# A change to a kernel

A Trainium2 kernel in Tile. Each change is traced through the code before it is run; then its result is given, and at the end why.

## The inputs

From the reference program:

~~~python
D_MODEL = 1024
BATCH = 1
SEQ = 256
DEPTH = 1
DEC_BATCH = 1
DEC_SEQ = 1024
PAST_LEN = 256
GRID_W = 64
MIX_WIDTH = D_MODEL
CONV_WIDTH = MIX_WIDTH // 2
SSD_WIDTH = MIX_WIDTH - CONV_WIDTH
SSD_HEAD_DIM = 64
SSD_HEADS = SSD_WIDTH // SSD_HEAD_DIM
SSD_GROUPS = 2
HEADS_PER_GROUP = SSD_HEADS // SSD_GROUPS
D_STATE = 128
CHUNK = 128
KSIZE = 3
D_FF = 2816
N_MOD = 6
EPS = 1e-6
SSD_CONV_CH = SSD_WIDTH + 2 * SSD_GROUPS * D_STATE
D_IN_PROJ = 3 * CONV_WIDTH + 2 * SSD_WIDTH + 2 * SSD_GROUPS * D_STATE + 2 * SSD_HEADS
kernel_name = "hybrid_shortconv_ssd_convffn_diffusion_step"
_drawn_inputs = setup_inputs
def setup_inputs(seed: int = 0) -> dict:
    key = jax.random.key(seed)
    ks = jax.random.split(key, 32)
    f32 = jnp.float32
    nrm = lambda k, shp, s: jax.random.normal(k, shp, f32) * s
    dt0 = jnp.exp(jax.random.uniform(ks[14], (DEPTH, 2, SSD_HEADS), f32, np.log(1e-3), np.log(1e-1)))
    return {
        "x_prompt": nrm(ks[0], (BATCH, SEQ, D_MODEL), 1.0),
        "x_sample": nrm(ks[1], (DEC_BATCH, DEC_SEQ, D_MODEL), 1.0),
        "state_ssd_fwd": nrm(ks[2], (DEC_BATCH, DEPTH, SSD_HEADS, SSD_HEAD_DIM, D_STATE), 0.5),
        "state_ssd_bwd": nrm(ks[3], (DEC_BATCH, DEPTH, SSD_HEADS, SSD_HEAD_DIM, D_STATE), 0.5),
        "c": nrm(ks[4], (DEC_BATCH, D_MODEL), 1.0),
        "c_ctx": nrm(ks[5], (D_MODEL,), 1.0),
        "g_norm1": 1.0 + nrm(ks[6], (DEPTH, D_MODEL), 0.02),
        "g_norm2": 1.0 + nrm(ks[7], (DEPTH, D_MODEL), 0.02),
        "w_ada": nrm(ks[8], (DEPTH, D_MODEL, N_MOD * D_MODEL), 0.5 * D_MODEL ** -0.5),
        "b_ada": nrm(ks[9], (DEPTH, N_MOD * D_MODEL), 0.02),
        "w_in": nrm(ks[10], (DEPTH, D_MODEL, D_IN_PROJ), D_MODEL ** -0.5),
        "w_conv_short": nrm(ks[11], (DEPTH, KSIZE, CONV_WIDTH), KSIZE ** -0.5),
        "w_conv_ssd": nrm(ks[12], (DEPTH, KSIZE, SSD_CONV_CH), KSIZE ** -0.5),
        "b_conv_ssd": nrm(ks[13], (DEPTH, SSD_CONV_CH), 0.02),
        "dt_bias": jnp.log(jnp.expm1(dt0)),
        "a_log": jnp.log(jax.random.uniform(ks[15], (DEPTH, 2, SSD_HEADS), f32, 1.0, 16.0)),
        "d_skip": 1.0 + nrm(ks[16], (DEPTH, SSD_HEADS), 0.1),
        "g_ssd_norm": 1.0 + nrm(ks[17], (DEPTH, SSD_WIDTH), 0.02),
        "w_out": nrm(ks[18], (DEPTH, MIX_WIDTH, D_MODEL), MIX_WIDTH ** -0.5),
        "w_up": nrm(ks[19], (DEPTH, D_MODEL, 2 * D_FF), D_MODEL ** -0.5),
        "w_ffn_conv": nrm(ks[20], (DEPTH, KSIZE, KSIZE, 2 * D_FF), KSIZE ** -1.0),
        "b_ffn_conv": nrm(ks[21], (DEPTH, 2 * D_FF), 0.02),
        "w_down": nrm(ks[22], (DEPTH, D_FF, D_MODEL), D_FF ** -0.5),
        "g_final": 1.0 + nrm(ks[23], (D_MODEL,), 0.02),
    }
def setup_inputs(seed=0):
    import zlib
    import numpy as np
    out = dict(_drawn_inputs(seed))
    spreads = {}
    factors = {'g_norm2': 8.0, 'd_skip': 3.871, 'g_ssd_norm': 8.0, 'b_ffn_conv': 8.0, 'g_final': 2.9}
    for name, (base, spread) in spreads.items():
        noise = np.random.default_rng([zlib.crc32(name.encode()), seed]).standard_normal(out[name].shape)
        drawn = base * np.exp(spread * noise) if base else spread * noise
        out[name] = __import__('jax').numpy.asarray(drawn.astype(out[name].dtype))
    for name, factor in factors.items():
        out[name] = (out[name] * factor).astype(out[name].dtype)
    return out
~~~

## The kernel

This version passes the check below. Parts that the changes do not touch are left out, as marked.

~~~python
import numpy as np
import concourse.bass as bass
import concourse.tile as tile
from concourse import mybir
F32 = mybir.dt.float32
F32R = mybir.dt.float32r
AF = mybir.ActivationFunctionType
ALU = mybir.AluOpType
PSUM = bass.MemoryType.PSUM
DRAM = bass.MemoryType.DRAM
P = 128
D = 1024
KT = D // P
TP, TS = 256, 1024
TT = TP + TS
L = 128
NH = 8
HD = 64
N_IN = 24
# ... lines 20 to 29 stand in the diff
_SM = [("g1", 8), ("g2", 8), ("gf", 8), ("wcs", 12), ("wcx", 24), ("bcx", 8), ("dsk", 4),
       ("gsd", 4), ("wff", 44 * 9), ("bff", 44), ("bada", 48), ("cc", 16)]
def _sm_offsets():
    out, o = {}, 0
    for n, w in _SM:
# ... lines 35 to 37 left out
SMO, SMW = _sm_offsets()
class Norm:
    pass
def body(nc, tc, A):
    cnt = [0]
    def T(pool, shape, tag, bufs, dt=F32):
# ... lines 44 to 49 stand in the diff
        g.__exit__(None, None, None)
    act = nc.scalar.activation
    V = nc.vector
    dma = nc.sync.dma_start
    def tt(out, a, b, op, eng=None):
        (eng or V).tensor_tensor(out=out, in0=a, in1=b, op=op)
    def stt(out, a, s, b, op0, op1):
        V.scalar_tensor_tensor(out=out, in0=a, scalar=s, in1=b, op0=op0, op1=op1)
    def ts(out, a, s1, s2, op0, op1):
        V.tensor_scalar(out=out, in0=a, scalar1=s1, scalar2=s2, op0=op0, op1=op1)
    g_dr, dr = open_pool("dr", space=DRAM)
    g_con, con = open_pool("con")
    g_wst, wst = open_pool("wst")
    sm = T(con, [P, SMW], "sm", 1)
    wff0, wff1 = SMO["wff"]
    dma(sm[:, wff1:], A["sm"][:, wff1:])
    dma(sm[:, 0:wff0], A["sm"][:, 0:wff0])
    def smv(n):
        a, b = SMO[n]
        return sm[:, a:b]
# ... lines 70 to 75 left out
    ones = T(con, [P, P], "ones", 1)
    V.memset(ones, 1.0)
    epsc = T(con, [P, 1], "epsc", 1)
    V.memset(epsc, EPS)
    arow = T(con, [40, 1], "arow", 1)
    act(arow, rows[:, 0:1], AF.Exp)
    ts(arow, arow, -1.0, None, ALU.mult, ALU.bypass)
    sc = T(con, [P, KT, 32], "sc", 1)
    V.memset(sc, 0.0)
# ... lines 85 to 93 stand in the diff
    def pacc():
        return T(ps, [P, 1024], "acc", 2)
    def pst():
        return T(ps, [P, 512], "yp", 1)
    def psa():
        return T(ps, [P, 512], "sa", 3)
    def wload(src, lo_eng, raw=None):
        if raw is None:
            raw = T(wst, [P, KT, P], "raw", 2)
        dma(raw, src)
        hi = T(wst, [P, KT, P], "whi", 3, F32R)
        act(hi, raw, AF.Copy)
# ... lines 106 to 120 stand in the diff
        pt = [psa(), psa()]
        for k in range(KT):
            w = wt()
            dma(w, A["w_ada"][k * P:(k + 1) * P, (cc - 2) * 1024:(cc - 1) * 1024])
            q = 32 * (k % 4)
            for i in range(2):
                nc.tensor.matmul(pt[i][q:q + 32, :], sc[:, k, :], w[:, i * 512:(i + 1) * 512],
                                 start=k < 4, stop=k >= 4, skip_group_check=True,
                                 tile_position=(0, q))
        for i in range(2):
            s = T(cv, [P, 1024], "cv", 4)
            act(s[:, 0:512], pt[i], AF.Copy)
            tp = psa()
            for b in range(4):
                nc.tensor.transpose(tp[:, b * P:(b + 1) * P], s[:, b * P:(b + 1) * P], ident)
            b0 = cc * 8 + i * 4
            V.tensor_reduce(out=mod[:, b0:b0 + 4, :],
                            in_=tp.rearrange("p (b g v) -> p b v g", b=4, g=4)[:, :, 0:2, :],
                            axis=mybir.AxisListType.X, op=ALU.add)
            tt(mod[:, b0:b0 + 4, :], mod[:, b0:b0 + 4, :],
               smv("bada")[:, b0:b0 + 4].unsqueeze(2).broadcast_to([P, 4, 2]), ALU.add)
# ... lines 142 to 144 left out
    def col(blk, k, v):
        return mod[:, blk * 8 + k, v:v + 1]
    def after(a, b):
        tc.add_manual_dep(a.ins, b.ins.name, mybir.DependencyInfo(
            mybir.DependencyClass.NoSync, mybir.DependencyReason.DATA), reason="table order")
    def lnexp_table(prev):
        t = nc.scalar.preload_act_table_set("natural_log_exp_and_others")
        after(t, prev)
        return t
    def rstd(out, acc_ap, n, psf, width, prev, behind=None):
        tab = lnexp_table(prev)
        for a in range(0, n, 512):
            b = min(n, a + 512)
            pp = psf()
            mm = nc.tensor.matmul(pp[:, 0:b - a], ones, acc_ap[:, a:b], start=True, stop=True)
            if behind is not None:
                after(mm, behind)
            ln = act(out[:, a:b], pp[:, 0:b - a], AF.Ln, scale=1.0 / width, bias=epsc)
            after(ln, tab)
        return act(out, out, AF.Exp, scale=-0.5)
    xT = A["xT"]
# ... lines 166 to 177 left out
    xs = [T(nrm, [P, TS], "x", 8) for _ in range(KT)]
    pr_s = [psa(), psa()]
    for k in range(KT):
        dma(xs[k], xT[:, k, TP:TT])
        q = T(cv, [P, TS], "cv", 4)
        sq = act(q, xs[k], AF.Square)
# ... lines 184 to 190 left out
    tab = lnexp_table(sq)
    rp = T(cv, [P, TP], "cv", 4)
    rs = T(cv, [P, TS], "cv", 4)
    for r, a, b, src in ((rp, 0, TP, pr_p[:, 0:TP]), (rs, 0, 512, pr_s[0]), (rs, 512, TS, pr_s[1])):
        after(act(r[:, a:b], src, AF.Ln, scale=1.0 / D, bias=epsc), tab)
        act(r[:, a:b], r[:, a:b], AF.Exp, scale=-0.5)
    for q in range(2):
        tt(xp[q], xp[q], rp.unsqueeze(1).broadcast_to([P, 4, TP]), ALU.mult)
    wdt = T(sd, [P, 640], "toks", 1)[:, 0:KT * 32].rearrange("p (k r) -> p k r", r=32)
    dma(wdt, A["w_dt"])
    hp_hi = [T(sd, [P, 4, TP], "bc", 4, F32R) for _ in range(2)]
    hp_lo = [T(sd, [P, 4, TP], "bc", 4, F32R) for _ in range(2)]
    hs_hi, hs_lo = [], []
# ... lines 204 to 216 stand in the diff
        tp = pst()
        for b in range(2):
            nc.tensor.transpose(tp[:, b * P:(b + 1) * P], s[:, b * P:(b + 1) * P], ident)
        V.tensor_reduce(out=modv[:, 0:2, k],
                        in_=tp[:, 0:2 * P].rearrange("p (b g v) -> p b v g", b=2, g=4)[:, :, 0:2, :],
                        axis=mybir.AxisListType.X, op=ALU.add)
        tt(modv[:, 0:2, k], modv[:, 0:2, k], badav[:, 0:2, k].unsqueeze(2).broadcast_to([P, 2, 2]),
# ... lines 224 to 233 left out
    pps = []
    pd_s = [psa(), psa()]
    ada_block(0)
    for k in range(KT):
        raw = T(wst, [P, N_LOOP, P], "raw", 2)
        dma(raw, A["w_l"][k])
        wh = T(wst, [P, N_LOOP, P], "whi", 3, F32R)
        act(wh, raw, AF.Copy)
        wl = T(wst, [P, N_LOOP, P], "wlo", 3, F32R)
# ... lines 243 to 247 left out
        hi = T(hsp, [P, TS], "h", 16, F32R)
        act(hi, x, AF.Identity, scale=aff[:, 0, k, 1:2], bias=col(0, k, 1))
        ts(x, x, aff[:, 0, k, 1:2], col(0, k, 1), ALU.mult, ALU.add)
        lo = T(hsp, [P, TS], "h", 16, F32R)
# ... lines 252 to 254 left out
        if k == 0:
            pps = [[pp[:, 0:512], pp[:, 512:1024]] for pp in (pacc(), pacc())]
        for t, pp in enumerate(pps):
# ... lines 258 to 270 left out
    for name, t0, n, v in (("p", 0, TP, 0), ("s", TP, TS, 1)):
        s = S()
        s.name, s.t0, s.T, s.v, s.nc, s.n = name, t0, n, v, n // L, 0
        s.chunks = [(a, min(a + 512, n)) for a in range(0, n, 512)]
        s.csd = T(dr, [2, 2, 4, n], f"csd{name}", 1)
        s.sbd = T(dr, [s.nc, P, 512], f"sbd{name}", 1)
# ... lines 277 to 282 stand in the diff
        s.n += 1
        wh, wl = wload(A["w_in"][m], lo_eng, T(nrm, [P, KT, P], "x", 8) if s.name == "p" else None)
        pp = psa() if s.name == "p" and s.n <= 2 else pacc()
        outs = []
        for a, b in s.chunks:
            outs.append((pp[:, a:b], (lambda k, a=a, b=b: s.hi(k)[:, a:b]),
                         (lambda k, a=a, b=b: s.lo(k)[:, a:b])))
        ends = mm3(outs, wh, wl, KT)
        mid_mm[0] = ends[KT // 2 - 1]
# ... lines 292 to 296 left out
    def xbc(s, i, out, lo_eng):
        w = [smv("wcx")[:, i * 3 + t:i * 3 + t + 1] for t in range(3)]
        b = smv("bcx")[:, i:i + 1]
        if s.name == "s" and i < N_LOOP:
# ... lines 301 to 306 left out
            stt(out[:, 511:TS - 1], u[1], w[2], out[:, 511:TS - 1], ALU.mult, ALU.add)
        else:
            pp = proj(s, 16 + i, lo_eng)
            act(out, pp, AF.Identity, scale=w[1], bias=b)
            conv1d_sb(out, pp, w, s.T)
        if s.name == "s":
            act(out, out, AF.Silu)
# ... lines 314 to 321 stand in the diff
        p1 = proj(s, j, lo_eng)
        u = T(cv, [P, n], "cv", 4)
        act(u, p1, AF.Copy)
        yield
        p2 = proj(s, 8 + j, lo_eng)
        tt(u, p2, u, ALU.mult)
        v = T(cv, [P, n], "cv", 4)
        act(v, u, AF.Copy, scale=w[1])
# ... lines 330 to 333 left out
        hi = T(cv, [P, n], "xl", 2, F32R)
        act(hi, v, AF.Copy)
        lo = T(cv, [P, n], "xl", 2, F32R)
# ... lines 337 to 354 left out
        tab = lnexp_table(vi)
# ... lines 356 to 364 left out
        act(w, lw, AF.Exp, scale=-1.0)
# ... lines 366 to 393 left out
    def dttok(s, v, e2, ce):
        s.tok = T(sd, [P, s.nc, 2, 40], f"tok{s.name}", 1)
        for c0 in range(0, s.nc, 4):
            cn = min(4, s.nc - c0)
            tp = psa()
            for c in range(cn):
                for i, src in enumerate((v, e2)):
                    o = (c * 2 + i) * 40
                    mm = nc.tensor.transpose(tp[:, o:o + 40], src[:, (c0 + c) * L:(c0 + c + 1) * L],
# ... lines 403 to 415 left out
    sw = [None]
    def tok_major(s, c, want_raw, r0):
        cl = slice(c * L, (c + 1) * L)
        xt = psa()
        for j in range(4):
            nc.tensor.transpose(xt[:, j * P:(j + 1) * P], s.X[j][:, cl], ident)
        bt = psa()
        for g in range(2):
# ... lines 424 to 435 stand in the diff
        ad = psa()
        for g in range(2):
            nc.tensor.matmul(ad[:, g * 256:(g + 1) * 256], btok[:, g, :],
                             xd[:, g * 256:(g + 1) * 256], start=True, stop=True)
        new = T(sw[0], [P, 512], tag, 3 if tag == "sb" else 3)
        if st is None:
            act(new, ad, AF.Copy)
# ... lines 443 to 447 left out
    def ssd_pass1(s):
        st = [None]
        def step(c):
            if st[0] is not None:
                dma(s.sbd[c], st[0])
            if c > 0 or s.name == "p":
                btok, xd, _ = tok_major(s, c, False, 32)
                st[0] = state_step(s, c, st[0], btok, xd, 32, "sb")
            if c == 0 and s.name == "p":
                dma(A["o_stb"], st[0])
        if s.name == "s":
            st[0] = T(sw[0], [P, 512], "sb", 3)
            dma(st[0], A["st"][:, 1])
        return [lambda c=c: step(c) for c in range(s.nc - 1, -1, -1)]
    def ssd_pass2(s, fill):
# ... lines 463 to 501 left out
        def output(u, g, behind):
            wm, csb = u.wm[g]
            if g == 0:
                u.yp = T(ps, [P, 4, L], "yp", 1)
            for hh in range(4):
                h = 4 * g + hh
                o = u.yp[64 * (h % 2):64 * (h % 2) + 64, h // 2, :]
                mms = [(u.xtok, wm[:, hh, :])]
                if u.sf is not None:
                    mms.append((u.sf, csb[:, hh, :]))
                if u.sb is not None:
                    mms.append((u.sb, csb[:, 4 + hh, :]))
                for i, (lt, rr) in enumerate(mms):
                    mm = nc.tensor.matmul(o, lt[:, h * HD:(h + 1) * HD], rr, start=i == 0,
                                          stop=i == len(mms) - 1, tile_position=(0, 64 * (h % 2)))
                    if behind is not None and hh == i == 0:
                        after(mm, behind)
            for j in range(2 * g, 2 * g + 2):
                stt(s.X[j][:, u.cl], s.X[j][:, u.cl], smv("dsk")[:, j:j + 1], u.yp[:, j, :],
                    ALU.mult, ALU.add)
        u = front(0)
        us = [(u, 0), (u, 1)]
# ... lines 524 to 530 stand in the diff
                us.append((u, i % 2))
                prep(*us[-1])
        if s.name == "p":
            dma(A["o_stf"], sf[0])
    PV, PG = nc.vector, nc.gpsimd
    SP.hi = lambda k: hp_hi[k // 4][:, k % 4]
    SP.lo = lambda k: hp_lo[k // 4][:, k % 4]
    xall = T(xy, [P, 4, TP], "xp", 1)
    bcall = T(sd, [P, 4, TP], "bcp", 1)
    SP.X = [xall[:, i] for i in range(4)]
    bcp = [bcall[:, i] for i in range(4)]
# ... lines 542 to 548 stand in the diff
    for i in range(8):
        xbc(SP, i, (SP.X + bcp)[i], PG if i % 3 else PV)
        if i == 5:
            pd_p = [psa()]
            dtmm(pd_p, range(KT), lambda k: xp[k // 4][:, k % 4], TP)
# ... lines 554 to 559 stand in the diff
            dts = dtstage(SP, d4_p, silu)
    for j in range(4):
        for _ in outa(SP, j, PG):
# ... lines 563 to 791 stand in the diff
            dma(raw, A["w_down"][off:off + nj * P * P].rearrange("(p j c) -> p j c", p=P, j=nj))
            wh = T(ff, [P, 4, P], "dhi", 2, F32R)[:, 0:nj]
# ... lines 794 to 810 stand in the diff
        j0 = sum(GROUPS[:gi])
        assert 2 * nj <= KT
        ws = []
        for m in range(0, KT, 2):
            raw = T(wst, [P, KT, P], "raw", 2)
            for i in range(2):
                off = (j0 * KT + (m + i) * nj) * P * P
                dma(raw[:, i * nj:(i + 1) * nj],
                    A["w_down"][off:off + nj * P * P].rearrange("(p j c) -> p j c", p=P, j=nj))
            if m < 6:
                wh = T(wst, [P, KT, P], "whi", 3, F32R)
                wl = T(wst, [P, KT, P], "wlo", 3, F32R)
                act(wh[:, 0:2 * nj], raw[:, 0:2 * nj], AF.Copy)
                tt(wl[:, 0:2 * nj], raw[:, 0:2 * nj], wh[:, 0:2 * nj].bitcast(F32), ALU.subtract, PG)
                ws += [(wh[:, i * nj:(i + 1) * nj], wl[:, i * nj:(i + 1) * nj]) for i in range(2)]
# ... lines 826 to 849 stand in the diff
                else:
                    tt(qs[0], qs[0], q, ALU.add)
            tab = None if last else lnexp_table(sq)
# ... lines 853 to 859 stand in the diff
            act(r, r, AF.Exp, scale=-0.5)
            for k in range(KT):
                if k in us:
# ... lines 863 to 884 stand in the diff
            left = list(range(0 if gi else N_BOUND, KT))
            def some(slot):
                if prev is not None:
                    todo = KT if gi else KT - N_BOUND
                    n = -((late - todo) * max(slot - 1, 0) // (2 * nj - 1))
                    if slot == 2 * nj:
# ... lines 891 to 893 left out
            for i in range(nj):
                cur.append(up_pair(blk, gi, j0 + i, hh, lambda: some(2 * i + 1)))
                some(2 * i + 2)
                if gi >= 1 and steps:
                    steps.pop(0)()
            prev = cur
        assert not steps
        if blk == 0:
# ... lines 902 to 908 stand in the diff
    a = {k: np.ascontiguousarray(np.asarray(v)) for k, v in inp.items()}
    f = np.float32
    def chan(v):
        return v.reshape(-1, P).T
    x = np.concatenate([a["x_prompt"][0], a["x_sample"][0]], axis=0)
    out = {"xT": x.T.reshape(KT, P, TT).transpose(1, 0, 2)}
# ... lines 915 to 926 left out
    blocks, j0 = [], 0
    for nj in GROUPS:
# ... lines 929 to 931 left out
    sm = {
# ... lines 933 to 968 left out
    arrays, A = {}, {}
    for n, v in lay.items():
        arrays[f"in_{n}"] = v
        A[n] = nc.dram_tensor(f"in_{n}", v.shape, mybir.dt.from_np(v.dtype), kind="ExternalInput").ap()
    for n, shape in _OUT:
        A[n] = nc.dram_tensor(f"out_{n}", shape, F32, kind="ExternalOutput").ap()
# ... lines 975 to 981 left out
~~~

## The check

Each version is built for the chip and then run in the instruction-level simulator with its race detector on. The run must end, and the outputs must be finite and agree with the reference within bounds. A version can fail by a data race, a semaphore race, a deadlock, NaN or inf, wrong values, a read of memory that it has not written, or a refusal by the build. The simulator fills memory that was never written with NaN and refuses most reads of bytes that still belong to an earlier tile. Tile gives a tile its slot at its first write; tiles of one tag take their slots in the order in which the code first writes them, while other ready work may be reordered; a deadlock over slots is found when the kernel is built.

## Change 1, to the kernel above

~~~diff
--- before.py
+++ after.py
@@ -20,10 +20,9 @@
 N_FF = 22
 GW = 64
 EPS = 1e-6
-TA = TP + 7 * GW
-TB = TT - TA
-OA = TP + 6 * GW
-OB = TT - OA
+HB = TS // 2
+O1 = HB - GW
+O2 = HB + GW
 GROUPS = [4, 4, 4, 4, 3, 3]
 N_LOOP = 2
 N_BOUND = 4
@@ -44,6 +43,8 @@
         cnt[0] += 1
         return pool.tile(list(shape), dt, tag=tag, bufs=bufs, name=f"{tag}_{cnt[0]}")
     def open_pool(name, side="left", **kw):
+        if "space" not in kw:
+            kw["reuse_waits"] = "tile"
         g = tc.tile_pool(name=name, bufs=1, side=side, **kw)
         return g, g.__enter__()
     def close_pool(g):
@@ -85,9 +86,9 @@
     act(sc[:, :, 0:2], smv("cc").rearrange("p (k v) -> p k v", v=2), AF.Silu)
     mod = T(con, [P, 48, 2], "mod", 1)
     aff = T(con, [P, 2, KT, 2], "aff", 1)
+    g_xy, xy = open_pool("xy", side="right")
+    g_cv, cv = open_pool("cv", side="right")
     g_hs, hsp = open_pool("hsp", side="right")
-    g_cv, cv = open_pool("cv", side="right")
-    g_xy, xy = open_pool("xy", side="right")
     g_sd, sd = open_pool("sd")
     g_nrm, nrm = open_pool("nrm")
     g_ps, ps = open_pool("ps1", space=PSUM)
@@ -106,15 +107,16 @@
         lo = T(wst, [P, KT, P], "wlo", 3, F32R)
         tt(lo, raw, hi.bitcast(F32), ALU.subtract, lo_eng)
         return hi, lo
-    def mm3(outs, wh, wl, n):
+    def mm3(outs, wh, wl, ks):
         mms = []
-        for k in range(n):
+        ks = list(range(ks)) if isinstance(ks, int) else ks
+        for k in ks:
             for o, rh, rl in outs:
-                nc.tensor.matmul(o, wh[:, k, :], rh(k), start=k == 0, stop=False)
+                nc.tensor.matmul(o, wh[:, k, :], rh(k), start=k == ks[0], stop=False)
             for o, rh, rl in outs:
                 nc.tensor.matmul(o, wh[:, k, :], rl(k), start=False, stop=False)
             for o, rh, rl in outs:
-                mm = nc.tensor.matmul(o, wl[:, k, :], rh(k), start=False, stop=k == n - 1)
+                mm = nc.tensor.matmul(o, wl[:, k, :], rh(k), start=False, stop=k == ks[-1])
             mms.append(mm)
         return mms
     def ada(cc, wt):
@@ -204,13 +206,13 @@
     modv = mod.rearrange("p (b k) v -> p b k v", k=KT)
     badav = smv("bada").rearrange("p (b k) -> p b k", k=KT)
     def ada_block(k):
-        wa = [T(xy, [P, 4, 2 * P], "xs", 4) for _ in range(2)]
+        wa = T(xy, [P, 2, 4, 2 * P], "xs", 2)
         for i in range(2):
-            dma(wa[i], A["w_ad1"][k, i])
+            dma(wa[:, i], A["w_ad1"][k, i])
         pm = psa()
         for j in range(KT):
             q = 32 * (j % 4)
-            nc.tensor.matmul(pm[q:q + 32, 0:2 * P], sc[:, j, :], wa[j // 4][:, j % 4, :],
+            nc.tensor.matmul(pm[q:q + 32, 0:2 * P], sc[:, j, :], wa[:, j // 4, j % 4, :],
                              start=j < 4, stop=j >= 4, skip_group_check=True, tile_position=(0, q))
         s = T(cv, [P, 2 * P], "cv", 4)
         act(s, pm[:, 0:2 * P], AF.Copy)
@@ -277,6 +279,7 @@
         sets.append(s)
     SP, SS = sets
     oad = T(dr, [4, 2, P, TT], "oad", 1)
+    yd = T(dr, [4, 2, P, TT], "yd", 1)
     zd = T(dr, [4, P, TT], "zd", 1)
     last_mm, mid_mm = [], [None]
     def proj(s, m, lo_eng):
@@ -314,8 +317,8 @@
     def zproj(s, j, lo_eng):
         pp = proj(s, 12 + j, lo_eng)
         z = T(cv, [P, s.T], "xl", 2)
-        act(z, pp, AF.Copy)
-        nc.scalar.dma_start(zd[j, :, s.t0:s.t0 + s.T], z)
+        s.zact = act(z, pp, AF.Silu)
+        dma(zd[j, :, s.t0:s.t0 + s.T], z)
     def outa(s, j, lo_eng):
         n = s.T
         w = [smv("wcs")[:, j * 3 + t:j * 3 + t + 1] for t in range(3)]
@@ -424,12 +427,12 @@
             nc.tensor.transpose(bt[:, g * P:(g + 1) * P], s.B[g][:, cl], ident)
         btok = T(sw[0], [P, 2, P], "btok", 2)
         act(btok.rearrange("p g n -> p (g n)"), bt[:, 0:256], AF.Copy)
-        xd = T(sw[0], [P, 512], "xd", 4)
+        xd = T(sw[0], [P, 512], "xd", 3)
         tt(xd.rearrange("p (h q) -> p h q", q=HD), xt.rearrange("p (h q) -> p h q", q=HD),
            s.tok[:, c, 1, r0:r0 + 8].unsqueeze(2).broadcast_to([P, NH, HD]), ALU.mult)
         xtok = None
         if want_raw:
-            xtok = T(sw[0], [P, 512], "xd", 4)
+            xtok = T(sw[0], [P, 512], "xd", 3)
             act(xtok, xt, AF.Copy)
         return btok, xd, xtok
     def state_step(s, c, st, btok, xd, r0, tag):
@@ -524,7 +527,7 @@
         for g in range(2):
             prep(u, g)
         for i in range(2 * s.nc):
-            output(*us[i], fill(s, i))
+            output(*us[i], fill(i))
             if i + 2 < 2 * s.nc:
                 if i % 2 == 0:
                     u = front(i // 2 + 1)
@@ -542,7 +545,8 @@
     SP.B, SP.C = bcp[0:2], bcp[2:4]
     SS.hi = lambda k: hs_hi[k]
     SS.lo = lambda k: hs_lo[k]
-    SS.X = [T(xy, [P, TS], "xs", 4) for _ in range(4)]
+    xpair = [T(xy, [P, 2, TS], "xs", 2) for _ in range(2)]
+    SS.X = [xpair[i // 2][:, i % 2] for i in range(4)]
     d4_s = dtcopy(SS, pd_s)
     for i in range(N_LOOP):
         xbc(SS, i, SS.X[i], PG)
@@ -554,6 +558,8 @@
             d4_p = dtcopy(SP, pd_p)
     act(xall, xall, AF.Silu)
     silu = act(bcall, bcall, AF.Silu)
+    def ada_s(cc):
+        ada(cc, lambda: T(nrm, [P, 1024], "x", 8))
     for j in range(4):
         zproj(SP, j, PG if j % 2 else PV)
         if j == 0:
@@ -563,229 +569,351 @@
             pass
         if j == 0:
             dttok(SP, *dts)
-    dts = dtstage(SS, d4_s, silu)
+        if j in (1, 3):
+            ada_s(2 + j // 2)
+    dts = dtstage(SS, d4_s, SP.zact)
     bcs = [T(sd, [P, TS], "bc", 4) for _ in range(4)]
     SS.B, SS.C = bcs[0:2], bcs[2:4]
     for i in range(N_LOOP, 8):
         xbc(SS, i, (SS.X + bcs)[i], PV)
         if i == 4:
             dttok(SS, *dts)
-        if i >= 4:
-            ada(i - 2, lambda: T(nrm, [P, 1024], "x", 8))
+        if i in (3, 5):
+            ada_s(4 + i // 5)
     make_aff(1, 4, "g2")
     close_pool(g_nrm)
     g_sw, sw[0] = open_pool("sw")
-    mask = sm[:, wff0:wff0 + 2 * L].rearrange("p (a l) -> p a l", a=2)
+    dma(sm[:, wff0:wff1], A["sm"][:, wff0:wff1])
+    mask = T(sw[0], [P, 2, L], "mask", 1)
     dma(mask, A["cst"][:, 168:168 + 256].rearrange("p (a l) -> p a l", a=2))
     SP.mask = SS.mask = mask
     def fillers():
+        for j in range(3):
+            yield from outa(SS, j, PG)
+            if j == 1:
+                for i in range(4):
+                    zproj(SS, i, PG)
+                    yield
+        yield from outa(SS, 3, PG)
+    filler = fillers()
+    def project():
+        next(filler, None)
+        return mid_mm[0]
+    for step in ssd_pass1(SP):
+        step()
+    ssd_pass2(SP, lambda i: project())
+    def gate_p():
+        z = T(cv, [P, 4, TP], "cv", 4)
+        dma(z, zd[:, :, 0:TP].rearrange("j p t -> p j t"))
+        tt(xall, xall, z, ALU.mult)
+        sq = act(z, xall, AF.Square)
+        tt(z[:, 0:2], z[:, 0:2], z[:, 2:4], ALU.add)
+        tab = lnexp_table(sq)
+        pp = pst()
+        for i in range(2):
+            mm = nc.tensor.matmul(pp[:, 0:TP], ones, z[:, i], start=i == 0, stop=i == 1)
+            if i == 0:
+                after(mm, last_mm[-1])
+        r = T(cv, [P, TP], "cv", 4)
+        after(act(r, pp[:, 0:TP], AF.Ln, scale=1.0 / 512, bias=epsc), tab)
+        act(r, r, AF.Exp, scale=-0.5)
         for j in range(4):
-            zproj(SS, j, PG)
+            stt(xall[:, j], xall[:, j], smv("gsd")[:, j:j + 1], r, ALU.mult, ALU.mult)
+        hi = T(cv, [P, 4, TP], "xl", 2, F32R)
+        act(hi, xall, AF.Copy)
+        lo = T(cv, [P, 4, TP], "xl", 2, F32R)
+        tt(lo, xall, hi.bitcast(F32), ALU.subtract)
+        for i, src in enumerate((hi, lo)):
+            dma(yd[:, i, :, 0:TP].rearrange("j p t -> p j t"), src.bitcast(F32))
+    steps = ssd_pass1(SS)
+    for i, step in enumerate(steps):
+        step()
+        if i % 2 == 1:
+            project()
+        if i == 1:
+            gate_p()
+    ph = Norm()
+    def open_prompt():
+        close_pool(g_hs)
+        close_pool(g_cv)
+        ph.g_mx, ph.mx = open_pool("mx", side="right")
+        ph.g_pf, ph.pf = open_pool("pf", side="right")
+    def split_wout(m):
+        return wload(A["w_out"][m], PG)
+    KS = [4, 5, 6, 7, 0, 1, 2, 3]
+    def load_mix(dst, t0, n, behind=None):
+        out = {}
+        for k in KS:
+            src = oad[k - 4] if k >= 4 else yd[k]
+            if n == TP:
+                t = T(dst, [P, 2, TP], "mx", 16, F32R)
+                dma(t.bitcast(F32), src[:, :, t0:t0 + n].rearrange("i p t -> p i t"))
+                out[k] = t[:, 0], t[:, 1]
+            else:
+                out[k] = []
+                for i in range(2):
+                    t = T(dst, [P, n], "mx", 16, F32R)
+                    dma(t.bitcast(F32), src[i, :, t0:t0 + n])
+                    out[k].append(t)
+        return out
+    def prompt_steps():
+        pf = ph.pf
+        mix = load_mix(ph.mx, 0, TP)
+        x1 = [T(pf, [P, 4, TP], "x1p", 2) for _ in range(2)]
+        for q in range(2):
+            dma(x1[q], xT[:, 4 * q:4 * q + 4, 0:TP])
+        xv = [x1[m // 4][:, m % 4] for m in range(KT)]
+        def pair_psum():
+            t = pacc()
+            return t[:, 0:TP], t[:, 512:512 + TP]
+        for m in range(KT):
+            if m % 2 == 0:
+                pps = pair_psum()
+            wh, wl = split_wout(m)
+            pp = pps[m % 2]
+            last_mm.append(mm3([(pp, lambda k: mix[k][0], lambda k: mix[k][1])], wh, wl, KS)[-1])
+            stt(xv[m], pp, col(2, m, 0), xv[m], ALU.mult, ALU.add)
             yield
+        def stats():
+            acc = T(pf, [P, 4, TP], "cg", 2)
+            q = T(pf, [P, 4, TP], "cg", 2)
+            act(acc, x1[0], AF.Square)
+            sq = act(q, x1[1], AF.Square)
+            tt(acc, acc, q, ALU.add)
+            tt(acc[:, 0:2], acc[:, 0:2], acc[:, 2:4], ALU.add)
+            tab = lnexp_table(sq)
+            pp = psa()
+            for i in range(2):
+                nc.tensor.matmul(pp[:, 0:TP], ones, acc[:, i], start=i == 0, stop=i == 1)
+            r = T(pf, [P, TP], "nr", 1)
+            after(act(r, pp[:, 0:TP], AF.Ln, scale=1.0 / D, bias=epsc), tab)
+            act(r, r, AF.Exp, scale=-0.5)
+            return r
+        r = stats()
+        h2 = []
+        for k in range(KT):
+            t = T(pf, [P, TP], "nq", 2)
+            tt(t, xv[k], r, ALU.mult)
+            hl = T(ph.mx, [P, 2, TP], "mx", 16, F32R)
+            act(hl[:, 0], t, AF.Identity, scale=aff[:, 1, k, 0:1], bias=col(3, k, 0))
+            ts(t, t, aff[:, 1, k, 0:1], col(3, k, 0), ALU.mult, ALU.add)
+            tt(hl[:, 1], t, hl[:, 0].bitcast(F32), ALU.subtract)
+            h2.append(hl)
+        yield
+        def up(m, pp, out):
+            wh, wl = wload(A["w_up"][m], PG)
+            last_mm.append(mm3([(pp, lambda k: h2[k][:, 0], lambda k: h2[k][:, 1])], wh, wl, KT)[-1])
+            w = [smv("wff")[:, m * 9 + t:m * 9 + t + 1] for t in range(9)]
+            act(out, pp, AF.Identity, scale=w[4], bias=smv("bff")[:, m:m + 1])
+            stt(out[:, 1:], pp[:, :TP - 1], w[3], out[:, 1:], ALU.mult, ALU.add)
+            stt(out[:, :TP - 1], pp[:, 1:], w[5], out[:, :TP - 1], ALU.mult, ALU.add)
+        def down(gi, g, m):
+            nj = GROUPS[gi]
+            j0 = sum(GROUPS[:gi])
+            raw = T(wst, [P, KT, P], "raw", 2)
+            for i in range(2):
+                off = (j0 * KT + (m + i) * nj) * P * P
+                dma(raw[:, i * nj:(i + 1) * nj],
+                    A["w_down"][off:off + nj * P * P].rearrange("(p j c) -> p j c", p=P, j=nj))
+            wh = T(wst, [P, KT, P], "whi", 3, F32R)
+            act(wh[:, 0:2 * nj], raw[:, 0:2 * nj], AF.Copy)
+            wl = T(wst, [P, KT, P], "wlo", 3, F32R)
+            tt(wl[:, 0:2 * nj], raw[:, 0:2 * nj], wh[:, 0:2 * nj].bitcast(F32), ALU.subtract, PG)
+            pps = pair_psum()
+            for i in range(2):
+                mm = mm3([(pps[i], lambda k: g[0][:, k], lambda k: g[1][:, k])],
+                         wh[:, i * nj:(i + 1) * nj], wl[:, i * nj:(i + 1) * nj], nj)
+                last_mm.append(mm[-1])
+                stt(xv[m + i], pps[i], col(5, m + i, 0), xv[m + i], ALU.mult, ALU.add)
+        prev = None
+        for gi, nj in enumerate(GROUPS):
+            j0 = sum(GROUPS[:gi])
+            cg = T(pf, [P, 4, TP], "cg", 2)
+            cu = T(pf, [P, 4, TP], "cu", 1)
+            for i in range(nj):
+                pps = pair_psum()
+                up(j0 + i, pps[0], cg[:, i])
+                up(N_FF + j0 + i, pps[1], cu[:, i])
+                yield
+                if prev is not None:
+                    down(gi - 1, prev, 2 * i)
+                    if i == nj - 1 and nj < 4:
+                        down(gi - 1, prev, 6)
+                    yield
+            a, b = cg[:, 0:nj], cu[:, 0:nj]
+            lnexp_table(act(a, a, AF.Silu))
+            tt(a, a, b, ALU.mult)
+            hi, lo = [T(pf, [P, 4, TP], "gp", 4, F32R)[:, 0:nj] for _ in range(2)]
+            act(hi, a, AF.Copy)
+            tt(lo, a, hi.bitcast(F32), ALU.subtract, PG)
+            prev = hi, lo
+        for m in range(0, KT, 2):
+            down(len(GROUPS) - 1, prev, m)
+            yield
+        r = stats()
+        for k in range(KT):
+            t = T(pf, [P, TP], "nq", 2)
+            stt(t, xv[k], smv("gf")[:, k:k + 1], r, ALU.mult, ALU.mult)
+            dma(A["o_y"][k, :, 0:TP], t)
+        yield
+    def gate_chunk(c):
+        pf = ph.pf
+        cl = slice(c * L, (c + 1) * L)
+        tl = slice(TP + c * L, TP + (c + 1) * L)
+        z = T(pf, [P, 4, L], "gz", 2)
+        dma(z, zd[:, :, tl].rearrange("j p t -> p j t"))
+        u = T(pf, [P, 4, L], "gu", 2, F32R)
+        uf = u.bitcast(F32)
+        for q in range(2):
+            tt(uf[:, 2 * q:2 * q + 2], xpair[q][:, :, cl], z[:, 2 * q:2 * q + 2], ALU.mult)
+        act(z, uf, AF.Square)
+        tt(z[:, 0:2], z[:, 0:2], z[:, 2:4], ALU.add)
+        pp = psa()
+        for i in range(2):
+            mm = nc.tensor.matmul(pp[:, 0:L], ones, z[:, i], start=i == 0, stop=i == 1)
+            if i == 0:
+                after(mm, last_mm[-1])
+        r = T(pf, [P, L], "gr", 1)
+        act(r, pp[:, 0:L], AF.Ln, scale=1.0 / 512, bias=epsc)
+        act(r, r, AF.Exp, scale=-0.5)
         for j in range(4):
-            yield from outa(SS, j, PG)
-    filler = fillers()
-    def fill(s, i):
-        if i % 2 == 0 if s.name == "p" else i % 3 != 2:
-            next(filler, None)
-            return mid_mm[0]
+            stt(uf[:, j], uf[:, j], smv("gsd")[:, j:j + 1], r, ALU.mult, ALU.mult)
+        hi = T(pf, [P, 4, L], "gh", 1, F32R)
+        act(hi, uf, AF.Copy)
+        tt(u, uf, hi.bitcast(F32), ALU.subtract)
+        for i, src in enumerate((hi, u)):
+            dma(yd[:, i, :, tl].rearrange("j p t -> p j t"), src.bitcast(F32))
+    N_PROJ = 8
+    more = [None]
+    def fill_s(i):
+        if i < N_PROJ:
+            return project()
+        if i == N_PROJ:
+            for _ in filler:
+                pass
+            open_prompt()
+            more[0] = prompt_steps()
+        else:
+            gate_chunk(i - N_PROJ - 1)
+        for _ in range(N_FILL):
+            next(more[0], None)
         return last_mm[-1]
-    for step in ssd_pass1(SS) + ssd_pass1(SP):
-        step()
-    ssd_pass2(SP, fill)
-    ssd_pass2(SS, fill)
-    for _ in filler:
-        pass
+    N_FILL = 5
+    ssd_pass2(SS, fill_s)
+    gate_chunk(7)
     close_pool(g_sw)
     close_pool(g_sd)
-    g_ya, ya = open_pool("ya")
-    g_yb, yb = open_pool("yb")
-    g_gt, gt_ = open_pool("gt")
-    mya = [[T(ya, [P, TA], "ya", 8, F32R) for _ in range(2)] for _ in range(4)]
-    myb = [[T(yb, [P, OB], "yb", 8, F32R) for _ in range(2)] for _ in range(4)]
-    def gate(s, behind):
-        n = s.T
-        acc = T(gt_, [P, n], "gq", 3)
-        for j in range(4):
-            z = T(gt_, [P, n], "gz", 2)
-            dma(z, zd[j, :, s.t0:s.t0 + n])
-            act(z, z, AF.Silu)
-            tt(s.X[j], s.X[j], z, ALU.mult)
-            if j == 0:
-                act(acc, s.X[j], AF.Square)
-            else:
-                q = T(gt_, [P, n], "gq", 3)
-                sq = act(q, s.X[j], AF.Square)
-                tt(acc, acc, q, ALU.add)
-        r = T(gt_, [P, n], "gq", 3)
-        rstd(r, acc, n, pst, 512, sq, behind)
-        for j in range(4):
-            y = s.X[j]
-            stt(y, y, smv("gsd")[:, j:j + 1], r, ALU.mult, ALU.mult)
-            parts = [(0, n, mya, s.t0)] if s.name == "p" else \
-                [(0, TA - TP, mya, TP), (TA - TP, TS, myb, 0)]
-            for a, b, dst, o in parts:
-                hi = dst[j][0][:, o:o + b - a]
-                act(hi, y[:, a:b], AF.Copy)
-                tt(dst[j][1][:, o:o + b - a], y[:, a:b], hi.bitcast(F32), ALU.subtract)
-    with tc.high_priority():
-        gate(SP, last_mm[-5])
-        gate(SS, last_mm[-3])
-    close_pool(g_xy)
-    close_pool(g_gt)
-    close_pool(g_cv)
-    close_pool(g_hs)
+    mix1 = load_mix(ph.mx, TP, HB)
+    g_xb, xb = open_pool("xb")
+    x1p = [T(xy, [P, 2, TS], "xs", 2) for _ in range(2)] + [T(xb, [P, 2, TS], "xs", 2) for _ in range(2)]
+    for q in range(4):
+        dma(x1p[q], xT[:, 2 * q:2 * q + 2, TP:TT])
+    x1 = [x1p[m // 2][:, m % 2] for m in range(KT)]
+    g_m2, mx2 = open_pool("mx2")
+    mix2 = load_mix(mx2, TP + HB, HB)
+    for _ in more[0]:
+        pass
+    close_pool(ph.g_pf)
     close_pool(g_ps)
     g_ps, ps = open_pool("ps2", space=PSUM)
-    g_oa, oa = open_pool("oa")
-    g_x1, x1p = open_pool("x1")
-    g_nt, nt = open_pool("nt")
-    g_ob, ob = open_pool("ob", side="right")
-    moa = [[T(oa, [P, TA], "oa", 8, F32R) for _ in range(2)] for _ in range(4)]
-    for j in range(4):
-        for i in range(2):
-            dma(moa[j][i].bitcast(F32), oad[j, i, :, 0:TA])
-    x1 = [T(x1p, [P, TT], "x1", 8) for _ in range(KT)]
-    for k in range(KT):
-        dma(x1[k], xT[:, k, :])
-    mob = [[T(ob, [P, TB], "ob", 8, F32R) for _ in range(2)] for _ in range(4)]
-    for j in range(4):
-        for i in range(2):
-            dma(mob[j][i].bitcast(F32), oad[j, i, :, TA:TT])
-    def pacc2():
-        return T(ps, [P, 1024], "acc", 3)
+    g_nt, nt = open_pool("nt", side="right")
+    def pac():
+        return T(ps, [P, 512], "acc", 5)
     def pdn():
-        return T(ps, [P, 512], "dn", 2)
-    mixa = mya + moa
-    mixb = myb + mob
-    PARTS_A = [(0, 0, TP, 0), (512, TP, TA, 1)]
-    PARTS_B = [(256, 0, 256, 1), (512, 256, TB, 1)]
-    def wout(src, parts, t0):
+        return T(ps, [P, 512], "dn", 3)
+    def wout(mix, a):
         for m in range(KT):
-            wh, wl = wload(A["w_out"][m], PV)
-            pp = pacc2()
-            outs = []
-            for c, a, b, v in parts:
-                outs.append((pp[:, c:c + b - a],
-                             (lambda k, a=a, b=b: src[k][0][:, a:b]),
-                             (lambda k, a=a, b=b: src[k][1][:, a:b])))
-            mm3(outs, wh, wl, KT)
-            for c, a, b, v in parts:
-                xx = x1[m][:, t0 + a:t0 + b]
-                stt(xx, pp[:, c:c + b - a], col(2, m, v), xx, ALU.mult, ALU.add)
+            wh, wl = split_wout(m)
+            pp = pac()
+            mm3([(pp, lambda k: mix[k][0], lambda k: mix[k][1])], wh, wl, KS)
+            xx = x1[m][:, a:a + HB]
+            stt(xx, pp, col(2, m, 1), xx, ALU.mult, ALU.add)
     def stat_steps(t0, n, st):
         def step(k):
             x = x1[k][:, t0:t0 + n]
             if k == 0:
-                st.acc = T(nt, [P, TA], "nacc", 1)[:, 0:n]
+                st.acc = T(nt, [P, O2], "nacc", 1)[:, 0:n]
                 act(st.acc, x, AF.Square)
             else:
-                q = T(nt, [P, TA], "nq", 2)[:, 0:n]
+                q = T(nt, [P, O2], "nq", 2)[:, 0:n]
                 st.sq = act(q, x, AF.Square)
                 tt(st.acc, st.acc, q, ALU.add)
         def fin():
-            st.r = T(nt, [P, TA], "nr", 1)[:, 0:n]
+            st.r = T(nt, [P, O2], "nr", 1)[:, 0:n]
             rstd(st.r, st.acc, n, pdn, D, st.sq)
         return [lambda k=k: step(k) for k in range(KT)] + [fin]
-    def norm2_steps(t0, n, parts, alloc, done):
+    def norm2_steps(a, pool, h2):
         st = Norm()
         def step(k):
-            t = T(nt, [P, TA], "nq", 2)[:, 0:n]
-            tt(t, x1[k][:, t0:t0 + n], st.r, ALU.mult)
-            hi, lo = alloc(k, 0), alloc(k, 1)
-            for c, a, b, v in parts:
-                act(hi[:, a:b], t[:, a:b], AF.Identity, scale=aff[:, 1, k, v:v + 1], bias=col(3, k, v))
-                ts(t[:, a:b], t[:, a:b], aff[:, 1, k, v:v + 1], col(3, k, v), ALU.mult, ALU.add)
+            t = T(nt, [P, O2], "nq", 2)[:, 0:HB]
+            tt(t, x1[k][:, a:a + HB], st.r, ALU.mult)
+            hi, lo = [T(pool, [P, HB], "mx", 16, F32R) for _ in range(2)]
+            act(hi, t, AF.Identity, scale=aff[:, 1, k, 1:2], bias=col(3, k, 1))
+            ts(t, t, aff[:, 1, k, 1:2], col(3, k, 1), ALU.mult, ALU.add)
             tt(lo, t, hi.bitcast(F32), ALU.subtract)
-            done(k, hi, lo)
-        return stat_steps(t0, n, st) + [lambda k=k: step(k) for k in range(KT)]
-    wout(mixa, PARTS_A, 0)
-    h2 = {}
-    def alloc_a(k, i):
-        return T(ya, [P, TA], "ya", 8, F32R) if k < 4 else T(oa, [P, TA], "oa", 8, F32R)
-    for f in norm2_steps(0, TA, PARTS_A, alloc_a, lambda k, hi, lo: h2.__setitem__(k, (hi, lo))):
+            h2.append((hi, lo))
+        return stat_steps(a, HB, st) + [lambda k=k: step(k) for k in range(KT)]
+    h2 = [[], []]
+    wout(mix1, 0)
+    for f in norm2_steps(0, ph.mx, h2[0]):
         f()
-    wout(mixb, PARTS_B, TA)
-    close_pool(g_ob)
-    dma(sm[:, wff0:wff1], A["sm"][:, wff0:wff1])
+    wout(mix2, HB)
     g_ff, ff = open_pool("ff")
-    h2d = T(dr, [KT, 2, P, TB], "h2d", 1)
     ptd = T(dr, [2 * N_FF, P, 2 * GW], "ptd", 1)
-    def norm2_b_steps():
-        def alloc(k, i):
-            return T(nt, [P, TB], "nh", 2, F32R)
-        def done(k, hi, lo):
-            dma(h2d[k, 0], hi.bitcast(F32))
-            dma(h2d[k, 1], lo.bitcast(F32))
-        return norm2_steps(TA, TB, [(0, 0, TB, 1)], alloc, done)
-    def up(blk, m, h2s):
+    NOS = [O1, O2]
+    TOS = [0, O1]
+    def up(blk, m, h):
         wh, wl = wload(A["w_up"][m], PG)
-        pp = pacc2()
-        parts = PARTS_A if blk == 0 else PARTS_B
-        outs = []
-        for c, a, b, v in parts:
-            outs.append((pp[:, c:c + b - a], (lambda k, a=a, b=b: h2s[k][0][:, a:b]),
-                         (lambda k, a=a, b=b: h2s[k][1][:, a:b])))
-        mm3(outs, wh, wl, KT)
+        pp = pac()
+        mm3([(pp, lambda k: h[k][0], lambda k: h[k][1])], wh, wl, KT)
         w = [smv("wff")[:, m * 9 + t:m * 9 + t + 1] for t in range(9)]
         bias = smv("bff")[:, m:m + 1]
-        cc = T(ff, [P, 768], "cc", 4)
+        cc = T(ff, [P, O2], "cc", 4)
         def tap(o, u, t):
             stt(o, u, w[t], o, ALU.mult, ALU.add)
+        u = pp.rearrange("p (r c) -> p r c", c=GW)
+        o = cc.rearrange("p (r c) -> p r c", c=GW)
         if blk == 0:
-            up_, op_ = pp[:, 0:TP], cc[:, 0:TP]
-            act(op_, up_, AF.Identity, scale=w[4], bias=bias)
-            u = pp[:, 512:960].rearrange("p (r c) -> p r c", c=GW)
-            o = cc[:, TP:768].rearrange("p (r c) -> p r c", c=GW)
-            act(o[:, 0:7], u, AF.Identity, scale=w[4], bias=bias)
-            act(o[:, 7], u[:, 6], AF.Identity, scale=w[1], bias=bias)
-            tap(o[:, 1:7], u[:, 0:6], 1)
-            tap(o[:, 1:8, 1:], u[:, 0:7, :GW - 1], 0)
-            tap(o[:, 1:8, :GW - 1], u[:, 0:7, 1:], 2)
-            tap(o[:, 0:7, 1:], u[:, :, :GW - 1], 3)
-            tap(o[:, 0:7, :GW - 1], u[:, :, 1:], 5)
-            tap(o[:, 0:6, 1:], u[:, 1:7, :GW - 1], 6)
-            tap(o[:, 0:6], u[:, 1:7], 7)
-            tap(o[:, 0:6, :GW - 1], u[:, 1:7, 1:], 8)
-            tap(op_[:, 1:], up_[:, :TP - 1], 3)
-            tap(op_[:, :TP - 1], up_[:, 1:], 5)
-            dma(ptd[m], cc[:, OA:768])
+            act(o[:, 0:8], u, AF.Identity, scale=w[4], bias=bias)
+            act(o[:, 8], u[:, 7], AF.Identity, scale=w[1], bias=bias)
+            tap(o[:, 1:8], u[:, 0:7], 1)
+            tap(o[:, 1:9, 1:], u[:, :, :GW - 1], 0)
+            tap(o[:, 1:9, :GW - 1], u[:, :, 1:], 2)
+            tap(o[:, 0:8, 1:], u[:, :, :GW - 1], 3)
+            tap(o[:, 0:8, :GW - 1], u[:, :, 1:], 5)
+            tap(o[:, 0:7, 1:], u[:, 1:8, :GW - 1], 6)
+            tap(o[:, 0:7], u[:, 1:8], 7)
+            tap(o[:, 0:7, :GW - 1], u[:, 1:8, 1:], 8)
+            dma(ptd[m], cc[:, O1:O2])
         else:
-            u = pp[:, 256:832].rearrange("p (r c) -> p r c", c=GW)
-            o = cc[:, 0:OB].rearrange("p (r c) -> p r c", c=GW)
             dma(cc[:, 0:2 * GW], ptd[m])
-            act(o[:, 2:10], u[:, 1:9], AF.Identity, scale=w[4], bias=bias)
+            act(o[:, 2:9], u[:, 1:8], AF.Identity, scale=w[4], bias=bias)
             tap(o[:, 1], u[:, 0], 4)
-            tap(o[:, 2:10, 1:], u[:, 0:8, :GW - 1], 0)
-            tap(o[:, 2:10], u[:, 0:8], 1)
-            tap(o[:, 2:10, :GW - 1], u[:, 0:8, 1:], 2)
-            tap(o[:, 1:10, 1:], u[:, :, :GW - 1], 3)
-            tap(o[:, 1:10, :GW - 1], u[:, :, 1:], 5)
-            tap(o[:, 0:9, 1:], u[:, :, :GW - 1], 6)
-            tap(o[:, 0:9], u, 7)
-            tap(o[:, 0:9, :GW - 1], u[:, :, 1:], 8)
+            tap(o[:, 2:9, 1:], u[:, 0:7, :GW - 1], 0)
+            tap(o[:, 2:9], u[:, 0:7], 1)
+            tap(o[:, 2:9, :GW - 1], u[:, 0:7, 1:], 2)
+            tap(o[:, 1:9, 1:], u[:, :, :GW - 1], 3)
+            tap(o[:, 1:9, :GW - 1], u[:, :, 1:], 5)
+            tap(o[:, 0:8, 1:], u[:, :, :GW - 1], 6)
+            tap(o[:, 0:8], u, 7)
+            tap(o[:, 0:8, :GW - 1], u[:, :, 1:], 8)
         return cc
-    NO = OA
-    assert OA == OB == 640
-    def up_pair(blk, gi, j, h2s, between):
-        cg = up(blk, j, h2s)
+    def up_pair(blk, gi, j, h, between):
+        n = NOS[blk]
+        cg = up(blk, j, h)
         between()
-        cu = up(blk, N_FF + j, h2s)
-        g = cg[:, 0:NO]
+        cu = up(blk, N_FF + j, h)
+        g = cg[:, 0:n]
         act(g, g, AF.Silu)
-        tt(g, g, cu[:, 0:NO], ALU.mult, PG if blk == 1 and gi == 0 else PV)
-        if gi % 2 == 0:
-            hi, lo = [T(yb, [P, NO], "yb", 8, F32R) for _ in range(2)]
-        else:
-            hi, lo = [T(ff, [P, NO], "g2", 8, F32R) for _ in range(2)]
+        tt(g, g, cu[:, 0:n], ALU.mult, PG if blk == 1 and gi == 0 else PV)
+        hi, lo = [T(ff, [P, O2], "g", 16, F32R)[:, 0:n] for _ in range(2)]
         act(hi, g, AF.Copy)
         tt(lo, g, hi.bitcast(F32), ALU.subtract, PG)
         return hi, lo
-    DPARTS = [[(0, TP, 0), (TP, NO, 1)], [(0, 320, 1), (320, NO, 1)]]
+    DPARTS = [[(0, O1)], [(0, 320), (320, O2)]]
     def down(blk, gi, gs, ms):
         nj = GROUPS[gi]
         j0 = sum(GROUPS[:gi])
-        t0 = 0 if blk == 0 else OA
         for m in ms:
             raw = T(ff, [P, 4, P], "draw", 2)[:, 0:nj]
             off = (j0 * KT + m * nj) * P * P
@@ -794,17 +922,17 @@
             act(wh, raw, AF.Copy)
             wl = T(ff, [P, 4, P], "dlo", 2, F32R)[:, 0:nj]
             tt(wl, raw, wh.bitcast(F32), ALU.subtract, PG)
-            for a, b, v in DPARTS[blk]:
+            for a, b in DPARTS[blk]:
                 o = pdn()[:, 0:b - a]
                 mm3([(o, (lambda k: gs[k][0][:, a:b]), (lambda k: gs[k][1][:, a:b]))], wh, wl, nj)
-                xx = x1[m][:, t0 + a:t0 + b]
-                stt(xx, o, col(5, m, v), xx, ALU.mult, ALU.add)
+                xx = x1[m][:, TOS[blk] + a:TOS[blk] + b]
+                stt(xx, o, col(5, m, 1), xx, ALU.mult, ALU.add)
     def final_steps(t0, n):
         st = Norm()
         def step(k):
-            t = T(nt, [P, TA], "nq", 2)[:, 0:n]
+            t = T(nt, [P, O2], "nq", 2)[:, 0:n]
             stt(t, x1[k][:, t0:t0 + n], smv("gf")[:, k:k + 1], st.r, ALU.mult, ALU.mult)
-            dma(A["o_y"][k, :, t0:t0 + n], t)
+            dma(A["o_y"][k, :, TP + t0:TP + t0 + n], t)
         return stat_steps(t0, n, st) + [lambda k=k: step(k) for k in range(KT)]
     def down_last(gi, gs):
         nj = GROUPS[gi]
@@ -826,24 +954,24 @@
             else:
                 for i in range(2):
                     r = raw[:, i * nj:(i + 1) * nj]
-                    wh = T(ya, [P, nj, P], "ya", 8, F32R)
+                    wh = T(mx2, [P, nj, P], "mx", 16, F32R)
                     act(wh, r, AF.Copy)
-                    wl = T(oa, [P, nj, P], "oa", 8, F32R)
+                    wl = T(mx2, [P, nj, P], "mx", 16, F32R)
                     tt(wl, r, wh.bitcast(F32), ALU.subtract, PG)
                     ws.append((wh, wl))
-        for a, b in ((0, 384), (384, NO)):
-            last = b == NO
-            t0, n = OA + a, b - a
+        for a, b in ((0, 320), (320, O2)):
+            last = b == O2
+            t0, n = O1 + a, b - a
             qs, us = [], {}
             for m in range(KT):
-                pp = pacc2()[:, 0:n]
+                pp = pac()[:, 0:n]
                 mm3([(pp, (lambda k: gs[k][0][:, a:b]), (lambda k: gs[k][1][:, a:b]))], *ws[m], nj)
                 xx = x1[m][:, t0:t0 + n]
                 stt(xx, pp, col(5, m, 1), xx, ALU.mult, ALU.add)
-                q = T(oa, [P, TA], "oa", 8)[:, 0:n]
+                q = T(mx2, [P, HB], "mx", 16)[:, 0:n]
                 sq = act(q, xx, AF.Square)
                 if not last or m in (2, 6):
-                    us[m] = T(ya, [P, TA], "ya", 8)[:, 0:n] if last else T(yb, [P, NO], "yb", 8)[:, 0:n]
+                    us[m] = T(ph.mx, [P, HB], "mx", 16)[:, 0:n]
                     act(us[m], xx, AF.Copy, scale=smv("gf")[:, m:m + 1])
                 if m == 0 or m >= 6:
                     qs.append(q)
@@ -853,7 +981,7 @@
             pr = pdn()[:, 0:n]
             for i, q in enumerate(qs):
                 nc.tensor.matmul(pr, ones, q, start=i == 0, stop=i == len(qs) - 1)
-            r = T(nt, [P, TA], "nr", 1)[:, 0:n]
+            r = T(nt, [P, O2], "nr", 1)[:, 0:n]
             ln = act(r, pr, AF.Ln, scale=1.0 / D, bias=epsc)
             if tab is not None:
                 after(ln, tab)
@@ -863,22 +991,14 @@
                     t = us[k]
                     tt(t, t, r, ALU.mult, PG)
                 else:
-                    t = T(yb, [P, NO], "yb", 8)[:, 0:n]
+                    t = T(ph.mx, [P, HB], "mx", 16)[:, 0:n]
                     stt(t, x1[k][:, t0:t0 + n], smv("gf")[:, k:k + 1], r, ALU.mult, ALU.mult)
-                (nc.scalar if last and k % 2 else nc.sync).dma_start(A["o_y"][k, :, t0:t0 + n], t)
+                (nc.scalar if last and k % 2 else nc.sync).dma_start(
+                    A["o_y"][k, :, TP + t0:TP + t0 + n], t)
     prev = None
     for blk in range(2):
-        steps = norm2_b_steps() if blk == 0 else final_steps(0, OA)
-        if blk == 0:
-            hh = [h2[k] for k in range(KT)]
-        else:
-            hh = []
-            for k in range(KT):
-                pr = [T(ya, [P, TA], "ya", 8, F32R) if k < 4 else T(oa, [P, TA], "oa", 8, F32R)
-                      for _ in range(2)]
-                for i in range(2):
-                    dma(pr[i][:, 0:TB].bitcast(F32), h2d[k, i])
-                hh.append(pr)
+        steps = norm2_steps(HB, mx2, h2[1]) if blk == 0 else final_steps(0, O1)
+        hh = h2[blk]
         for gi, nj in enumerate(GROUPS):
             cur, j0 = [], sum(GROUPS[:gi])
             late = 4 if blk == 1 and gi == len(GROUPS) - 1 else 1
@@ -902,7 +1022,7 @@
             down(blk, len(GROUPS) - 1, prev, range(N_BOUND))
         else:
             down_last(len(GROUPS) - 1, prev)
-    for g in (g_ff, g_nt, g_x1, g_oa, g_yb, g_ya, g_wst, g_con, g_ps, g_dr):
+    for g in (g_ff, g_m2, g_xb, g_nt, ph.g_mx, g_xy, g_wst, g_con, g_ps, g_dr):
         close_pool(g)
 _OUT = [("o_y", (KT, P, TT)), ("o_stf", (P, 512)), ("o_stb", (P, 512))]
 def _layout(inp):
~~~

### Trace

**Step 1. Hunks in order.**
- Constants: TA/TB/OA/OB become HB=512, O1=448, O2=576.
- `open_pool`: `reuse_waits="tile"` on every pool that has no `space`.
- The right stack is now xy, cv, hsp.
- `mm3` takes a list of k.
- `ada_block`: one `[P,2,4,256]` tile, tag "xs", 2 slots.
- New DRAM tile `yd`. `zproj` applies Silu and sets `s.zact`.
- "xd" goes from 4 slots to 3. `fill(i)` replaces `fill(s, i)`.
- `xpair` tiles back SS.X. The `ada` calls move.
- wff is loaded at sw, and the mask gets its own tile.
- New fillers, `gate_p`, `prompt_steps`, `gate_chunk`, `fill_s`.
- The sample FFN runs in two halves of 512; ps2 is acc×5 and dn×3; `down_last` uses mx and mx2.

**Step 2. `mm3`.** With KS=[4,5,6,7,0,1,2,3], `start=k == ks[0]` fires at k=4 and `stop` at k=3. An integer argument becomes `list(range(ks))`. Each caller passes one output per bank, so every start clears only its own bank. `mix[k]` takes `oad[k-4]` for k≥4 and `yd[k]` otherwise, matching the old `mya + moa`.

**Step 3. "xs".** Slots are 2×8192 B. Eight `wa` tiles come first, then `xpair[0]` (first written by xbc i=0), then `xpair[1]` (i=2). `wa[:, j // 4, j % 4, :]` is 256 wide, which matches `pm[..., 0:2 * P]`.

**Step 4. ada order.** j=1,3 give cc=2,3; i=3,5 give `4 + i//5` = 4,5. All four blocks are written before `make_aff(1, 4, "g2")`. The nrm pool is still open. `ada` needs two "sa" slots at a time and has three; `pd_s` and `pd_p` have been copied out by then.

**Step 5. Mask and wff.** Does any reader of wff come before its load? The first is prompt `up`, inside pass 2, and `dma(sm[:, wff0:wff1], ...)` stands at sw's opening. The mask no longer lies in those bytes.

**Step 6. `gate_p`.** It runs after `ssd_pass2(SP, ...)`, so xall is final. z is `[P,4,256]`, within a 4096 B slot. Squares fold 4→2 and two matmuls sum them: 512 channels, scale 1/512. The z from `zd` is already Silu'd. "cv" takes z and r, and "xl" takes hi and lo. Tiles that outa holds across a yield are earlier in the tag's order; gate_p's z and r fit beside them in the four "cv" slots, so they do not wait for the readers of those tiles. `pst()` is one yp bank, taken in code order.

**Step 7. Pass 2 fill.** `output(*us[i], fill(i))` evaluates fill first. For i=0..7 it projects. At i=8 it drains the filler, so oad and zd for the sample are complete. It then closes hsp and cv, which is last-in first-out for xy, cv, hsp. Whether front or prep uses cv afterwards lies in left-out lines and is not guessed.
gate_chunk(c) runs at i=9+c and needs outputs through 2c+1; done are 0..8+c. c=0: 1≤8. c=3: 7≤11. c=6: 13≤14. c=7 runs after the loop. X chunks are only read, never overwritten.

**Step 8. Space at the prompt stage.** mx is 16×2048=32 KiB. pf is x1p 8, cg 8, cu 4, gp 16, nr 1, nq 2, gz 4, gu 4, gr 0.5, gh 2 = 49.5 KiB. Together 81.5 KiB against hsp 64 + cv 24 = 88 KiB released. sw gains 1 KiB for the mask and loses 2 KiB of xd.

**Step 9. Prompt arithmetic.** `pair_psum` puts its halves at columns 0 and 512, separate banks. For nj=4, downs cover m=0,2,4,6; for nj=3, 0,2,4 plus `down(gi - 1, prev, 6)`. `down` reads only the first 2·nj slabs of wh and wl, exactly those written. The final group goes through the last loop. gp holds two generations in 4 slots. stats: eight squares fold to 4, then 2, with scale 1/D.

**Step 10. Slot cycle over "mx"?** Prompt mix takes 8 slots and prompt h2 the other 8. `mix1 = load_mix(ph.mx, TP, HB)` is written before `for _ in more[0]`. Yields number 8+1+4+8+8+8=37 before group 4, and 8×5=40 are taken, so `up` still reads h2 after mix1's code. Could mix1's ninth tile wait for ever? It waits for the h2 readers. They need wst tiles, pf tiles and PSUM, none of which comes from mix1, and no later tile of that mx pool is required by them. The stalled loads are not first writes of any tag those steps use, so other ready work passes them. The `after` edges run backwards to earlier PE instructions. No cycle forms.

**Step 11. Late pools, in bytes.** Visible con: about 5,120. wst 32,768; xb 16,384; mx2 32,768; ff 9,216+36,864+12,288=58,368. Left side: 145,408. Right side: xy 20,480, mx 32,768, nt 4×2,304=9,216, total 62,464. Sum 207,872 against about 208 KiB, which the Trainium skill's SBUF page gives as usable after the descriptor scratch. It fits by about 5,000 B; con tiles in left-out lines are small constants, with cst's 168 columns already counted. PSUM: 5+3=8 banks.

**Step 12. Convolution halves.** Block 0, u rows 0..7: `o[:, 8]` starts with w1 from row 7; taps 0,2 fill 1..8; taps 6..8 fill 0..6. Rows 7 and 8 are saved as columns 448:576, which is 2·GW. Block 1, o[0]=row 7 and u[0]=row 8: `tap(o[:, 1], u[:, 0], 4)` adds row 8's centre without repeating the bias; rows 9..15 start with w4 and bias; taps 6..8 from rows 8..15 reach rows 7..14. Every tap appears once.

**Step 13. FFN schedule.** The "g" tag has 16 slots: prev ≤8 plus cur ≤8. Steps number 8+1+8=17 and the pops for gi≥1 are 4+4+4+3+3=18, so `assert not steps` holds. h2[1] reuses mix2's slots after wout(mix2). Block 0 downs write x1 columns 0:448 while norm2 reads 512:1024. `final_steps(0, O1)` starts at block 1's gi=1, after block 0's remaining downs. `down_last` covers 448..1024 as 320+256. In mx2, four weight tiles plus q tiles stay within 16; in ph.mx, us and t follow the readers of h2[0].

**Step 14. Operands and closing order.** GpSimd receives SBUF operands only in the new lines; PSUM inputs go to Vector or Scalar, one per instruction. yd is written by queue DMAs from tiles and read through the same DRAM tile, so its dependencies are recorded. The final closes are ff, m2, xb, wst, con on the left and nt, mx, xy on the right, both in stack order.

**Step 15. Weighing.** No certain fault emerges. The riskiest new access is the mix1 load into slots still held by the prompt's h2; it is closed by `for _ in more[0]`, whose steps need nothing from mix1. Remaining doubt rests on the unseen front and prep after cv closes, the `reuse_waits` option, and the roughly 5 KiB space margin. The forecast is a pass.

Verdict before the run: it passes the check (chance of passing: 77 in 100).

### Result

The version passed the check.

## Why change 1 passed

A near version read memory that it had not written, or went out of bounds:

~~~text
RuntimeError: Attempt to read data for sbuf tensor sm_1_63 (id: 6) accessed memory that's uninitialized
~~~

From that version to this one:

~~~diff
--- before.py
+++ after.py
@@ -584,4 +584,5 @@
     close_pool(g_nrm)
     g_sw, sw[0] = open_pool("sw")
+    dma(sm[:, wff0:wff1], A["sm"][:, wff0:wff1])
     mask = T(sw[0], [P, 2, L], "mask", 1)
     dma(mask, A["cst"][:, 168:168 + 256].rearrange("p (a l) -> p a l", a=2))
~~~

The place most likely to break is the `wff` part of `sm`. The two loads at the start, `dma(sm[:, wff1:], ...)` and `dma(sm[:, 0:wff0], ...)`, skip it. The passing kernel kept the mask in its first columns and loaded it by `dma(sm[:, wff0:wff1], ...)` just before `ff` opened, ahead of every FFN `up`.

The change brings the prompt FFN into pass 2 of the sample. Its `up` reads `smv("wff")` as tap weights while `sw` is still open. The weights must therefore arrive earlier. The load now stands straight after `sw` opens, before any prompt step is written, and the mask has its own tile, `T(sw[0], [P, 2, L], "mask", 1)`, so nothing else occupies those columns. Tile orders the reads behind this DMA.

The near version differs by that one load. Its printed lines then contain no writer of these columns, and its message names `sm_1_63` as read while uninitialized. The exact reader is not named; likely the first prompt `up`, whose `stt` calls take `w[3]` and `w[5]` and whose `act` takes `w[4]`. The deciding rule, that never-written bytes may not be read as operands such as these, is the checker's and appears in the message.

On a chip. No chip run of this version is shown, and a pass in the simulator leaves that open.

The trace in hindsight. The forecast was right. Step 5 decided it: it asked who writes `wff` before the prompt `up` and closed on the load at the opening of `sw`, with the mask moved out.

Step 10 has one false phrase: "The `after` edges run backwards to earlier PE instructions". In the remaining prompt steps, the edges made by `lnexp_table` and `after(act(r, ...), tab)` join ScalarE instructions; they still point backwards, so no cycle follows.

Step 3's "Eight `wa` tiles" and step 11's con total rest partly on left-out lines, and step 7 left front and prep open. The pass settles, for this build and simulator run, the doubts about `cv` closing, `reuse_waits` and the late pools' space margin of about 5,000 bytes.

To carry over. When a change moves a consumer earlier or removes a late load of a tile filled in pieces, list which column ranges each DMA writes, and check that every range has its load before the first reader in the new order.
